# A change to a kernel

A Trainium2 kernel in Tile for eight cores. Each change is traced through the code before it is run; then its result is given, and at the end why.

## The inputs

From the reference program:

~~~python
D_MODEL = 1024
BATCH = 1
SEQ = 512
DEPTH = 1
CHUNK = 64
Q_BLOCK = 128
N_MEM = 256
MIX_WIDTH = D_MODEL
FOX_WIDTH = MIX_WIDTH // 2
HGRN_WIDTH = MIX_WIDTH - FOX_WIDTH
FOX_HEAD_DIM = 64
FOX_HEADS = FOX_WIDTH // FOX_HEAD_DIM
HGRN_KEY_DIM = 128
HGRN_HEADS = HGRN_WIDTH // HGRN_KEY_DIM
HGRN_VAL_DIM = HGRN_WIDTH // HGRN_HEADS
X_HEADS = 4
X_HEAD_DIM = D_MODEL // X_HEADS
D_FF = 4 * D_MODEL
EPS = 1e-6
SPLITS = (FOX_WIDTH, FOX_WIDTH, FOX_WIDTH, FOX_HEADS, HGRN_WIDTH, HGRN_WIDTH, HGRN_WIDTH, HGRN_WIDTH)
IN_COLS = sum(SPLITS)
kernel_name = "hymba_fox_hgrn2_memory_block"
_drawn_inputs = setup_float32
def setup_float32(seed: int = 0) -> dict:
    key = jax.random.key(0)
    ks = jax.random.split(key, 20)
    nrm = lambda k, shape, s: jax.random.normal(k, shape, jnp.float32) * s
    gain = lambda k, shape: 1.0 + 0.02 * jax.random.normal(k, shape, jnp.float32)
    return {
        "x": nrm(ks[0], (BATCH, SEQ, D_MODEL), 1.0),
        "mem": nrm(ks[1], (BATCH, N_MEM, D_MODEL), 1.0),
        "norm_mix_g": gain(ks[2], (DEPTH, D_MODEL)),
        "w_in": nrm(ks[3], (DEPTH, D_MODEL, IN_COLS), D_MODEL ** -0.5),
        "fox_f_bias": 1.0 + 0.1 * jax.random.normal(ks[4], (DEPTH, FOX_HEADS), jnp.float32),
        "hgrn_lb_logits": nrm(ks[5], (DEPTH + 1, HGRN_WIDTH), 0.1),
        "hgrn_norm_g": gain(ks[6], (DEPTH, HGRN_VAL_DIM)),
        "w_out": nrm(ks[7], (DEPTH, MIX_WIDTH, D_MODEL), MIX_WIDTH ** -0.5),
        "norm_x_g": gain(ks[8], (DEPTH, D_MODEL)),
        "norm_mem_g": gain(ks[9], (DEPTH, D_MODEL)),
        "w_xq": nrm(ks[10], (DEPTH, D_MODEL, D_MODEL), D_MODEL ** -0.5),
        "w_xkv": nrm(ks[11], (DEPTH, D_MODEL, 2 * D_MODEL), D_MODEL ** -0.5),
        "w_xo": nrm(ks[12], (DEPTH, D_MODEL, D_MODEL), D_MODEL ** -0.5),
        "norm_ff_g": gain(ks[13], (DEPTH, D_MODEL)),
        "w1": nrm(ks[14], (DEPTH, D_MODEL, D_FF), D_MODEL ** -0.5),
        "w2": nrm(ks[15], (DEPTH, D_FF, D_MODEL), D_FF ** -0.5),
        "final_norm_g": gain(ks[16], (D_MODEL,)),
    }
def setup_float32(seed=0):
    import zlib
    import numpy as np
    out = dict(_drawn_inputs(seed))
    spreads = {}
    factors = {'norm_mix_g': 3.644,
     'fox_f_bias': 2.781,
     'hgrn_lb_logits': 8.0,
     'hgrn_norm_g': 6.769,
     'norm_x_g': 8.0,
     'norm_mem_g': 8.0,
     'norm_ff_g': 11.574,
     'final_norm_g': 8.212}
    for name, (base, spread) in spreads.items():
        noise = np.random.default_rng([zlib.crc32(name.encode()), seed]).standard_normal(out[name].shape)
        drawn = base * np.exp(spread * noise) if base else spread * noise
        out[name] = __import__('jax').numpy.asarray(drawn.astype(out[name].dtype))
    for name, factor in factors.items():
        out[name] = (out[name] * factor).astype(out[name].dtype)
    return out
def setup_inputs():
    return {k: jnp.asarray(v).astype(jnp.bfloat16) for k, v in setup_float32(0).items()}
~~~

## The kernel

This version passes the check below. Parts that the changes do not touch are left out, as marked.

~~~python
import ml_dtypes
import numpy as np
from concourse import bass, mybir
from concourse.libnrt import PhysicalAddress, get_dma_mask_from_physical, logical_to_physical_core_id
BF = mybir.dt.bfloat16
HF = mybir.dt.float16
F32 = mybir.dt.float32
ACT = mybir.ActivationFunctionType
OP = mybir.AluOpType
AX = mybir.AxisListType
EPS = 1e-6
NEG = -1e30
CLAMP = -40.0
ENG = mybir.EngineType
POOL = [ENG.Pool]
LEVELS = (1, 2, 4, 8, 16, 32, 64)
def input_shard_spec():
    every = ("core_a", "core_b", "hbm")
    return {
        "x": (None, "hbm", None),
        "mem": (None, "hbm", None),
        "fox_f_bias": (None, every),
        "hgrn_lb_logits": (None, ("core_a", "core_b")),
        "w1": (None, None, ("core_b", "hbm")),
        "w2": (None, ("core_b", "hbm"), None),
    }
def const_table():
# ... lines 28 to 31 left out
    for w in LEVELS:
        ref = (t // (2 * w)) * 2 * w + w - 1
        first = (t % (2 * w)) < w
        ws.append(np.where(first, (s > t) & (s <= ref), (s > ref) & (s <= t)))
        same = (s // (2 * w)) == (t // (2 * w))
        masks.append((same & ((s % (2 * w)) < w) & ~first)[:, (t % (2 * w) >= w)[0]])
    blocks = [s <= t, s > t, s % 32 == t % 32, t > s] + ws
    cat = np.concatenate([np.broadcast_to(b, (128, 128)) for b in blocks], axis=1)
    return cat.astype(np.float32).astype(np.uint8), np.concatenate(masks, axis=1).astype(np.uint8)
def core_map(arm):
    me = arm.logical % 8
    base = arm.logical - me
    phys = [logical_to_physical_core_id(base + t, arm.node_id_4, trn_type="TRN2") for t in range(8)]
    return me, phys, [PhysicalAddress.from_phys(p) for p in phys]
def engine_split(me, phys, dests, per):
    legal = {t: get_dma_mask_from_physical(phys[me], phys[t]) for t in dests}
    taken, out = 0, {}
    for t in sorted(dests, key=lambda t: bin(legal[t]).count("1")):
        mine = [e for e in range(16) if (legal[t] & ~taken) >> e & 1]
        mine.sort(key=lambda e: sum(legal[u] >> e & 1 for u in dests))
        mine = mine[:per]
        assert len(mine) == per
        out[t] = mine
        taken |= sum(1 << e for e in mine)
    return out
def bits(es):
    return sum(1 << e for e in es)
def kernel(tc, ins, outs):
    with tc.manual_schedule():
        body(tc, ins, outs)
def body(tc, ins, outs):
    nc = tc.nc
    V, S, T, G, Y = nc.vector, nc.scalar, nc.tensor, nc.gpsimd, nc.sync
    out = outs[0]
    sync_dep = mybir.DependencyInfo(mybir.DependencyClass.Sync, mybir.DependencyReason.DATA)
    tables = const_table()
    table = nc.inline_tensor(tables[0], name="consts")
# ... lines 69 to 71 left out
    def act(o, i, f, **kw):
        return S.activation(o, i, f, **kw)
    with (
        tc.sbuf_pool(name="sb", bufs=1) as sb,
    ):
        def tile(shape, dt, name, tag=None):
            return sb.tile(shape, dt, name=name, tag=tag or name)
        xo_ = [tile([128, 8, 128], HF, f"xo{i}") for i in range(2)]
        xp_ = [tile([128, 8, 128], HF, f"xp{i}") for i in range(2)]
        mT = [tile([128, 8, 128], HF, f"mT{i}") for i in range(2)]
        kvK = tile([128, 8, 256], HF, "kvK")
        kvV = tile([128, 4, 2, 256], HF, "kvV")
# ... lines 84 to 90 left out
        IDN_ = tile([128, 128], BF, "IDN")
        IDN = IDN_[:]
# ... lines 93 to 95 left out
        NEGI = tile([128, 128], BF, "NEGI")
# ... lines 97 to 105 left out
        lbr = tile([128, 2, 128], BF, "lbr")
        fbias = tile([128, 1], BF, "fbias")
        flag = tile([128, 1], F32, "flag")
        chain = []
        def load(o, i, eng=None):
            return (eng or Y).dma_start(out=o, in_=i)
        def paced(o, i, depth, eng=None):
            d = (eng or Y).dma_start(out=o, in_=i)
            if len(chain) >= depth:
                tc.add_manual_dep(d.ins, chain[-depth].ins.name, sync_dep, reason="paced")
            chain.append(d)
        for j in range(2):
            load(xm[:, j, :], ins["x"][0, j * 128:(j + 1) * 128, :])
        load(IDN, identity[:, :], S)
        load(gains[0:8, :], ins["norm_mix_g"][0].rearrange("(k p) -> k p", p=128), S)
        for i, nm in enumerate(("norm_mem_g", "norm_x_g", "norm_ff_g")):
            load(gains[8 + i * 8:16 + i * 8, :], ins[nm][0].rearrange("(k p) -> k p", p=128), G)
        load(gains[32:33, :], ins["hgrn_norm_g"][:, :], G)
        load(mm_[:], ins["mem"][0])
        load(lbr[:], ins["hgrn_lb_logits"][:, :].unsqueeze(0).to_broadcast([128, 2, 128]), G)
        load(cu8[:], masks[:, :], G)
        load(fbias[:], ins["fox_f_bias"][:, :].to_broadcast([128, 1]), G)
        pid_sp = Y.partition_id()
        pid_pe = T.partition_id()
        pid_g = G.partition_id()
        load(flag[:], flags[bass.ds(pid_g, 1), :].to_broadcast([128, 1]), G)
        head = pid_sp // 2
        wr = ins["w_in"][0].rearrange("(k p) c -> p k c", p=128)
        wfox = wr[:, :, 0:1536].rearrange("p k (g c) -> p k g c", g=3)
        whg = wr[:, :, 1544:3592].rearrange("p k (g c) -> p k g c", g=4)
        def load_hg(i, depth):
            paced(win[:, :, 256 + i * 128:384 + i * 128], whg[:, :, i, bass.ds(head * 128, 128)], depth)
# ... lines 138 to 142 left out
        TRI, REV, SEL, MU = (cbf[:, i * 128:(i + 1) * 128] for i in range(4))
        WLV = cbf[:, 512:1408 - 0]
        MASK = cu8[:]
        S.preload_act_table_set("natural_log_exp_and_others")
        ONES_ = tile([128, 128], BF, "ONES")
        ONES = ONES_[:]
# ... lines 149 to 157 left out
        V.memset(ONES, 1.0)
        lrow = tile([128, 5, 128], F32, "lrow")
        G.tensor_tensor(lrow[:, 0, :], lbr[:, 0, :], lbr[:, 1, :], OP.subtract)
        G.tensor_scalar(lrow[:, 0, :], lrow[:, 0, :], CLAMP, None, OP.max)
        for g_ in gath[1:]:
            G.memset(g_[:].bitcast(F32), 0.0)
# ... lines 164 to 167 left out
        def rsqrt_act(o, i, n=128):
            act(o, i, ACT.Ln, bias=epsb[0:n])
            act(o, o, ACT.Exp, scale=-0.5)
        with tc.collective(
            replica_groups=[list(range(8))],
            shared_outs=[xp_[0][:], xp_[1][:], mT[1][:], kvK[:], kvV[:], mixT[:], mixH[:], hnq[0][:], hnq[1][:], yrecv[0][:], yrecv[1][:],
                         gath[0][:], gath[1][:], gath[2][:], r2q[:], kvx[:]],
            sems=17,
        ) as cc:
            s_x0, s_x1, s_m, s_k, s_v, s_fox, s_hg, s_hn, s_hn2, s_y0, s_y1, s_y2, s_g0, s_g1, s_g2, s_r, s_kx = cc.sems
            def dst(ap, pa, sem):
                return bass.Dst(ap, rid=pa.rid, pnc=pa.pnc, write_sem=sem.sem)
            def send_each(*moves):
                for arm in tc.SwitchCoreId(POOL, n=256):
                    me, phys, pas = core_map(arm)
                    for dests_of, per, src_of, dst_of, sem in moves:
                        dests = dests_of(me)
                        m = engine_split(me, phys, dests, per)
                        cc.remote_dma_fused([
                            bass.RemoteDMATransfer(dma_engine_mask=bits(m[t]), srcs=[src_of(me, t)],
                                                   dsts=[dst(dst_of(me, t), pas[t], sem)])
                            for t in dests])
            def send_all(*move):
                send_each(move)
            def part(t):
                return (t // 4 * 2 + t % 4 // 2) * 64
            def by_owner(ap):
                return ap.rearrange("p (o t x) -> p t o x", o=4, t=2)
            def by_time(ap):
                return ap.rearrange("p (t o x) -> p t o x", o=4, t=2)
            def quad(me):
                return [me - me % 4 + i for i in range(4)]
# ... lines 200 to 202 left out
            if True:
                def bank(name, dt=F32, shape=None):
                    return ps.tile(shape or [128, 512], dt, name=name, tag="g", bufs=4)
                psw = tc.psum_pool(name="psw", bufs=1)
                pw = psw.__enter__()
                def wide(name, dt=F32, shape=None):
                    return pw.tile(shape or [128, 1024], dt, name=name, tag="w", bufs=2)
                warm = wide("warm")
                def spin(n, o=None):
                    for _ in range(n):
                        T.matmul(warm[:, 0:512] if o is None else o, zer[:, 0:128], zer[:], start=True, stop=True)
                spin(7)
                gT = tile([128, 33], BF, "gT")
                scr = tile([128, 1024], BF, "scr")
                class Norm:
                    pass
                def norm_sq(src, nm):
                    c = Norm()
                    c.src, c.nm = src, nm
                    c.ms = tile([128, 3], F32, "ms" + nm)
                    act(scr[:, 0:640], src[:, 0:640], ACT.Square, scale=1.0 / 32, accum_out=c.ms[:, 0:1])
                    V.scalar_tensor_tensor(scr[:, 640:1024], src[:, 640:1024], 1.0 / 1024, src[:, 640:1024],
                                           OP.mult, OP.mult, accum_out=c.ms[:, 1:2])
                    V.tensor_scalar(c.ms[:, 1:2], c.ms[:, 1:2], EPS, None, OP.add)
                    return c
                def norm_rs(c):
                    act(c.ms[:, 2:3], c.ms[:, 0:1], ACT.Ln, bias=c.ms[:, 1:2])
                    act(c.ms[:, 2:3], c.ms[:, 2:3], ACT.Exp, scale=-0.5)
                def norm_xn(c):
                    c.xn = sb.tile([128, 1024], HF, name="xn" + c.nm, tag="xn", bufs=2)
                    V.tensor_scalar(c.xn[:], c.src, c.ms[:, 2:3], None, OP.mult)
                def norm_T(c):
                    c.pt = bank("pt" + c.nm, HF, [128, 8, 128])
                    for k in range(8):
                        T.transpose(c.pt[:, k, :], c.xn[:, k * 128:(k + 1) * 128], IDN16[:])
                def norm_ev(c, dst_, g):
                    return V.tensor_tensor(dst_[:], c.pt[:], g.unsqueeze(2).to_broadcast([128, 8, 128]), OP.mult)
                def send_pair(*moves):
                    send_each(*((lambda me: [me ^ 1], 16, lambda me, t, a=a: a[:], lambda me, t, b=b: b[:], sem)
                                for a, b, sem in moves))
                    for _, b, sem in moves:
                        cc.wait_inc(sem, 16, acquire=[b[:]])
                x0 = norm_sq(xm[:, 0, :], "x0")
                norm_rs(x0)
                x1 = norm_sq(xm[:, 1, :], "x1")
                norm_rs(x1)
                V.tensor_copy(IDN16[:], IDN)
                norm_xn(x0)
                gps = bank("gps", BF, [128, 33])
                T.transpose(gps[:], gains[:], IDN[0:33, 0:33])
                V.tensor_copy(gT[:], gps[:])
                gx, gff, ghg = gT[:, 16:24], gT[:, 24:32], gT[:, 32:33]
                msm = tile([128, 2], F32, "msm")
                act(scr[:], mm_[:], ACT.Square, scale=1.0 / 32, accum_out=msm[:, 0:1])
                rsqrt_act(msm[:, 1:2], msm[:, 0:1])
                act(lrow[:, 1, :], lrow[:, 0, :], ACT.Exp, scale=-1.0)
                act(lrow[:, 1, :], lrow[:, 1, :], ACT.Ln, bias=1.0)
                norm_T(x0)
                norm_xn(x1)
                spin(3)
                norm_T(x1)
                norm_ev(x0, xo_[0], gT[:, 0:8])
                m_ = Norm()
                m_.src, m_.nm, m_.ms = mm_[:], "m", None
                m_.xn = sb.tile([128, 1024], HF, name="xnm", tag="xn", bufs=2)
                V.tensor_scalar(m_.xn[:], mm_[:], msm[:, 1:2], None, OP.mult)
                g32 = tile([128, 8], F32, "g32")
                V.tensor_copy(g32[:], gps[:, 8:16])
                ev1 = norm_ev(x1, xo_[1], gT[:, 0:8])
                first = len(chain)
                for g_ in (2, 0, 1):
                    paced(win[:, :, g_ * 64:g_ * 64 + 64], wfox[:, :, g_, bass.ds(pid_sp * 64, 64)], 4)
                load_hg(3, 3)
                xkvr = ins["w_xkv"][0].rearrange("(k p) c -> p k c", p=128)
                paced(wkv[:], xkvr[:, :, bass.ds(pid_sp * 256, 256)], 3)
                def load_sq(dst_, nm, ks, depth=2):
                    r = ins[nm][0].rearrange("(k p) c -> p k c", p=128)
                    for k in ks:
                        paced(dst_[:, k:k + 2, :], r[:, k:k + 2, :], depth)
                load_sq(wout, "w_out", (0, 2, 4, 6), 3)
                load_sq(wxq, "w_xq", (0, 2), 3)
                tc.add_manual_dep(chain[first].ins, ev1.ins.name, sync_dep, reason="after the exchange")
                spin(2)
                norm_T(m_)
                def ev_m(ks):
                    for k in ks:
                        act(mT[0][:, k, :], m_.pt[:, k, :], ACT.Copy, scale=g32[:, k:k + 1])
                send_pair((xo_[0], xp_[0], s_x0), (xo_[1], xp_[1], s_x1))
                ev_m(range(8))
                V.tensor_tensor(lrow[:, 2, :], lrow[:, 0, :], lrow[:, 1, :], OP.add)
                act(lrow[:, 3:5, :], lrow[:, 1:3, :], ACT.Exp, scale=-1.0)
                fb32 = tile([128, 1], F32, "fb32")
                V.tensor_copy(fb32[:], fbias[:])
                G.tensor_copy(cbf[:], cbf_[:])
                lbrow = lrow[:, 3:4, :].to_broadcast([128, 2, 128])
                omrow = lrow[:, 4:5, :].to_broadcast([128, 2, 128])
                r0 = (pid_pe % 2) * 2
                r1 = r0 * -1 + 2
                sides = ((xo_, r0), (xp_, r1))
                def proj_tk(xt, o):
                    for k in range(8):
                        T.matmul(o, xt[:, k, :], win[:, k, 384:640], start=k == 0, stop=k == 7)
                class Chunk:
                    pass
                def chunk(nm):
                    c = Chunk()
                    c.tk = bank("tk" + nm, F32, [128, 2, 256])
                    c.it = tile([128, 2, 128], HF, "it" + nm)
                    c.lf = tile([128, 2, 128], HF, "lf" + nm)
                    c.kt = tile([128, 2, 128], HF, "kt" + nm)
                    c.zc, c.e, c.a, c.f = (tile([128, 2, 128], F32, f"w{nm}{i}") for i in range(4))
                    return c
                O = chunk("O")
                proj_tk(xo_[0], O.tk[:, 0, :])
                proj_tk(xo_[1], O.tk[:, 1, :])
                fmq = bank("fmq", F32, [128, 2, 128])
                for j in range(2):
                    for k in range(8):
                        T.matmul(fmq[:, j, :], win[:, k, 256:384], xo_[j][:, k, :], start=k == 0, stop=k == 7)
                fmq = fmq[:].rearrange("p a b -> p (a b)")
                kq = tile([128, 2, 256], HF, "kq")
                sgq = tile([128, 256], F32, "sgq")
                V.tensor_scalar(O.zc[:], O.tk[:, :, 0:128], CLAMP, None, OP.max)
                act(O.e[:], O.zc[:], ACT.Exp, scale=-1.0)
                act(O.a[:], O.e[:], ACT.Ln, bias=1.0)
                V.tensor_tensor(O.f[:], O.e[:], lbrow, OP.mult)
                G.tensor_tensor(O.zc[:], O.zc[:], O.a[:], OP.add)
                act(O.f[:], O.f[:], ACT.Ln, bias=1.0)
                act(O.it[:], O.tk[:, :, 128:256], ACT.Copy)
                V.tensor_scalar(sgq[:], fmq, CLAMP, None, OP.max)
                V.tensor_tensor(O.lf[:], O.f[:], O.a[:], OP.subtract)
                act(O.zc[:], O.zc[:], ACT.Exp, scale=-1.0)
                G.tensor_tensor(O.kt[:], O.zc[:], omrow, OP.mult)
                send_pair((mT[0], mT[1], s_m))
                pick = tile([128, 32], BF, "pick")
                G.tensor_copy(pick[:], IDN_[:, bass.ds(pid_g // 4 * 64 + pid_g % 4 // 2 * 32, 32)])
                tokB = tile([128, 2], BF, "tokB")
                tokW = tile([128, 2, 128], BF, "tokW")
                for j, c in enumerate((x0, x1)):
                    G.tensor_scalar(tokB[:, j:j + 1], c.ms[:, 2:3], 1.0, None, OP.min)
                    G.tensor_copy(tokW[:, j, :], tokB[:, j:j + 1].to_broadcast([128, 128]))
                G.tensor_scalar(NEGI[:], IDN, NEG, None, OP.mult)
                act(sgq[:], sgq[:], ACT.Exp, scale=-1.0)
                act(sgq[:], sgq[:], ACT.Ln, bias=1.0)
                P_ = chunk("P")
                proj_tk(xp_[0], P_.tk[:, 0, :])
                DA = wide("DA", F32, [128, 8, 128])
                DB = wide("DB", F32, [128, 8, 128])
# ... lines 351 to 357 left out
                EE = tile([128, 16, 128], HF, "EE")
                EA, EB = EE[:, 0:8, :], EE[:, 8:16, :]
                act(EA, DA[:], ACT.Exp)
                act(sgq[:], sgq[:], ACT.Exp, scale=-1.0)
                V.tensor_copy(kq[:, 0, :], ktp[:])
                act(EB, DB[:], ACT.Exp)
                proj_tk(xp_[1], P_.tk[:, 1, :])
                VF = bank("VF")
                vf = VF[:, 0:260].rearrange("p (j c) -> p j c", j=4)
# ... lines 367 to 373 left out
                def proj_qk(side):
                    xt, rr = side
                    for j in range(2):
                        for k in range(8):
                            T.matmul(qk[:, bass.ds((rr + j) * 128, 128)], win[:, k, 0:128], xt[j][:, k, :],
                                     start=k == 0, stop=k == 7)
                XK = tile([128, 15, 128], HF, "XK")
                XQ = tile([128, 15, 128], HF, "XQ")
                ATAB = tile([128, 2048], HF, "ATAB")
                X = {"kA": XK[:, 0:8, :], "kB": XK[:, 8:15, :], "qB": XQ[:, 0:8, :], "qA": XQ[:, 8:15, :]}
                def prod(eng, nm, E, o, which, cnt):
                    eng.tensor_tensor(X[nm], E[:, 0:cnt, :],
                                      kq[:, which:which + 1, o:o + 128].to_broadcast([128, cnt, 128]), OP.mult)
                prod(V, "kA", EA, 0, 0, 8)
                V.tensor_tensor(kq[:, 1, :], sgq[:], fmq, OP.mult)
                prod(V, "qA", EA, 0, 1, 7)
                V.tensor_scalar(P_.zc[:], P_.tk[:, :, 0:128], CLAMP, None, OP.max)
                act(P_.e[:], P_.zc[:], ACT.Exp, scale=-1.0)
                act(P_.a[:], P_.e[:], ACT.Ln, bias=1.0)
                fl = tile([128, 6, 4], F32, "fl")
                V.tensor_scalar(fl[:, 0, :], ffl, fb32[:], 0.0, OP.add, OP.min)
                V.tensor_scalar(fl[:, 5, :], ffl, fb32[:], -1.0, OP.add, OP.mult)
                V.scalar_tensor_tensor(fl[:, 1, :], ffl, fb32[:], fl[:, 5, :], OP.add, OP.min)
                act(fl[:, 2, :], fl[:, 1, :], ACT.Exp)
                act(fl[:, 3, :], fl[:, 2, :], ACT.Ln, bias=1.0)
                prod(V, "kB", EB, 128, 0, 7)
# ... lines 400 to 404 left out
                G.tensor_tensor(P_.f[:], P_.e[:], lbrow, OP.mult)
                G.tensor_tensor(P_.zc[:], P_.zc[:], P_.a[:], OP.add)
                Gps = {}
                def scores(nm, o):
                    Gp = wide("G" + nm)
                    T.matmul(Gp[:, 0:128], kq[:, 0, o:o + 128], kq[:, 1, o:o + 128], start=True, stop=True)
                    for l in range(7):
                        c = lev(l)
                        T.matmul(Gp[:, c.start:c.stop].rearrange("p (b w) -> p b w", w=LEVELS[l]), X["k" + nm][:, l, :],
                                 second(X["q" + nm][:, l, :], l), start=True, stop=True)
                    Gps[nm] = Gp
                def lev(l):
                    return slice(128 + l * 64, 192 + l * 64)
                def second(ap, l):
                    return ap.rearrange("p (b h w) -> p b h w", h=2, w=LEVELS[l])[:, :, 1, :]
                AT = {"A": ATAB[:, 0:576], "B": ATAB[:, 1024:1600]}
                def mask(nm):
                    V.tensor_tensor(AT[nm], Gps[nm][:, 0:576], MASK, OP.mult)
                def intra(nm, j, o):
                    T.matmul(o, O.it[:, j, :], AT[nm][:, 0:128], start=True, stop=False)
                    for l in range(7):
                        T.matmul(second(o, l), O.it[:, j, :],
                                 AT[nm][:, lev(l)].rearrange("p (b w) -> p b w", w=LEVELS[l]), start=False, stop=False)
                Fp = VF[:, 260:264]
                nFh = [tile([128, 4], BF, f"nFh{c}") for c in range(2)]
                dF = [tile([128, 4, 128], BF, f"dF{c}") for c in range(2)]
                def cumsum():
                    n = 0
                    for c in range(2):
                        T.matmul(Fp, TRI, flh[:, c, :], start=c == 0, stop=False)
                        for d in range(1, 4):
                            n += 1
                            T.matmul(Fp[:, d:4], ONES, flh[:, c, 0:4 - d], start=False, stop=n == 6)
                def diag(eng, c):
                    eng.tensor_tensor(dF[c][:], IDN.unsqueeze(1).to_broadcast([128, 4, 128]),
                                      nFh[c][:].unsqueeze(2).to_broadcast([128, 4, 128]), OP.mult)
                proj_qk(sides[0])
                proj_qk(sides[1])
                scores("A", 0)
                cumsum()
                V.tensor_scalar(nFh[0][:], Fp, -1.0, None, OP.mult)
                V.scalar_tensor_tensor(nFh[1][:], Fp, -1.0, nFh[0][:], OP.mult, OP.subtract)
                diag(G, 0)
                diag(V, 1)
                qT = tile([128, 512], HF, "qT")
                act(qT[:], qk[:], ACT.Copy, scale=0.125)
                act(kTz[0:64, :], qk[64:128, :], ACT.Copy)
                act(P_.f[:], P_.f[:], ACT.Ln, bias=1.0)
                act(P_.zc[:], P_.zc[:], ACT.Exp, scale=-1.0)
                act(P_.it[:], P_.tk[:, :, 128:256], ACT.Copy)
                act(vh[:, :, 0:64], vf[:, :, 0:64], ACT.Copy)
                G.tensor_tensor(P_.kt[:], P_.zc[:], omrow, OP.mult)
                V.tensor_tensor(P_.lf[:], P_.f[:], P_.a[:], OP.subtract)
                scores("B", 128)
                fmg = bank("fmg", F32, [128, 2, 128])
                for j in range(2):
                    for k in range(8):
                        T.matmul(fmg[:, j, :], win[:, k, 640:768], xo_[j][:, k, :], start=k == 0, stop=k == 7)
                fmg = fmg[:].rearrange("p a b -> p (a b)")
                sgg = tile([128, 256], F32, "sgg")
                gate = tile([128, 256], F32, "gate")
                V.tensor_scalar(sgg[:], fmg, CLAMP, None, OP.max)
                act(sgg[:], sgg[:], ACT.Exp, scale=-1.0)
                act(sgg[:], sgg[:], ACT.Ln, bias=1.0)
                def carry():
                    GX = bank("GX")
                    Dc = GX[:, 0:384].rearrange("p (a b) -> p a b", a=3)
                    T.matmul(Dc[:, 0, :], O.lf[:, 0, :], TRI, start=True, stop=True)
                    T.matmul(Dc[:, 1, :], REV, P_.lf[:, 0, :], start=True, stop=False)
                    T.matmul(Dc[:, 1, :], ONES, P_.lf[:, 1, :], start=False, stop=True)
                    T.matmul(Dc[:, 2, :], REV, P_.lf[:, 1, :], start=True, stop=True)
                    Gx = GX[:, 384:512]
                    T.matmul(Gx, X["kA"][:, 7, :], X["qB"][:, 7, :], start=True, stop=True)
                    act(EP[:], Dc[:, 1:3, :], ACT.Exp)
                    G.tensor_tensor(kdec[:], EP[:], P_.kt[:], OP.mult)
                    return Dc, Gx, GX[:, 0:128]
                def carry2(Dc, Gx, _):
                    act(Ei[:, 0, :], Dc[:, 0, :], ACT.Exp)
                    act(Eb[:], Dc[:, 0, 127:128], ACT.Exp)
                    act(ATx[:], Gx, ACT.Copy)
                    G.tensor_tensor(Xi[:, 0, :], Ei[:, 0, :], kq[:, 1, 0:128], OP.mult)
                    G.tensor_scalar(Xi[:, 1, :], X["qB"][:, 7, :], Eb[:], None, OP.mult)
                ATx = tile([128, 128], HF, "ATx")
                EP = tile([128, 2, 128], HF, "EP")
                Ei = tile([128, 2, 128], HF, "Ei")
                Eb = tile([128, 1], F32, "Eb")
                kdec = tile([128, 2, 128], HF, "kdec")
                Xi = tile([128, 2, 128], HF, "Xi")
                fs_ = [tile([128, 3], F32, f"fs{j}") for j in range(4)]
                P = [tile([128, (j + 1) * 128], HF, f"P{j}") for j in range(4)]
                pT = [tile([128, j + 1, 128], HF, f"pT{j}") for j in range(4)]
                s1s = {}
                def fox_s(j):
                    w = (j + 1) * 128
                    s1 = s1s[j] = bank(f"s1_{j}")
                    T.matmul(s1[:, 0:w], qT[:, j * 128:w], kTz[:, 0:w], start=True, stop=False)
                    for c in range(2):
                        T.matmul(s1[:, 0:w], ONES, dF[c][:, 0:j + 1, :], start=False, stop=False)
                    T.matmul(s1[:, j * 128:w], NEGI[:], MU, start=False, stop=True)
                def fox_e(j):
                    s1, w = s1s[j], (j + 1) * 128
                    V.tensor_reduce(fs_[j][:, 0:1], s1[:, 0:w], AX.X, OP.max, negate=True)
                    act(P[j][:], s1[:, 0:w], ACT.Exp, bias=fs_[j][:, 0:1], accum_out=fs_[j][:, 1:2])
                def fox_n(j, eng=V):
                    V.reciprocal(fs_[j][:, 2:3], fs_[j][:, 1:2])
                    eng.tensor_scalar(P[j][:], P[j][:], fs_[j][:, 2:3], None, OP.mult)
                def fox_t(j, eng):
                    ptp = bank(f"ptp{j}", HF, [128, 4, 128])
                    for i in range(j + 1):
                        T.transpose(ptp[:, i, :], P[j][:, i * 128:(i + 1) * 128], IDN16[:])
                    if eng is S:
                        act(pT[j][:], ptp[:, 0:j + 1, :], ACT.Copy)
                    else:
                        V.tensor_copy(pT[j][:], ptp[:, 0:j + 1, :])
                kps = wide("kps")[:, 0:512].rearrange("p (i b) -> p i b", i=2)
                def keys(i):
                    for j in range(2):
                        for k in range(8):
                            T.matmul(kps[:, i, j * 128:(j + 1) * 128], wkv[:, k, i * 128:(i + 1) * 128],
                                     mT[j][:, k, :], start=k == 0, stop=k == 7)
                Ssb = tile([128, 128], HF, "Ssb")
                osq = tile([128, 256], BF, "osq")
                og = tile([128, 256], F32, "og")
                ors = tile([128, 256], F32, "ors")
                rec = tile([128, 256], HF, "rec")
                ksend = tile([128, 2, 256], HF, "ksend")
                vsend = tile([128, 2, 256], HF, "vsend")
                fox_o = [tile([64, 256], HF, f"fox_o{i}") for i in range(2)]
                fox_s(3)
                cx = carry()
                Sp = cx[2]
                fox_e(3)
                carry2(*cx)
                mask("A")
                fox_s(2)
                fox_e(2)
                fox_s(1)
                fox_e(1)
                fox_n(3)
                for j in range(2):
                    T.matmul(Sp, kdec[:, j, :], P_.it[:, j, :], start=j == 0, stop=j == 1)
                fox_s(0)
                fox_e(0)
                act(sgg[:], sgg[:], ACT.Exp, scale=-1.0)
                act(Ssb[:], Sp, ACT.Copy, scale=flag[:])
                keys(0)
                act(ksend[:, 0, :], kps[:, 0, :], ACT.Copy)
                fox_n(2)
                fox_t(3, V)
                V.scalar_tensor_tensor(gate[:], fmg, ghg, sgg[:], OP.mult, OP.mult)
                fox_n(1, G)
                fox_n(0, G)
                mask("B")
                fox_t(2, S)
                keys(1)
                act(ksend[:, 1, :], kps[:, 1, :], ACT.Copy)
                fox_t(1, S)
                fox_t(0, V)
                Oh = wide("Oh")[:, 0:256]
                intra("A", 0, Oh[:, 0:128])
                T.matmul(Oh[:, 0:128], Ssb[:], Xi[:, 0, :], start=False, stop=True)
                intra("B", 1, Oh[:, 128:256])
                T.matmul(Oh[:, 128:256], O.it[:, 0, :], ATx[:], start=False, stop=False)
                T.matmul(Oh[:, 128:256], Ssb[:], Xi[:, 1, :], start=False, stop=True)
                vps = bank("vps", HF, [128, 2, 256])
                for j in range(2):
                    for i in range(2):
                        T.transpose(vps[:, j, i * 128:(i + 1) * 128], ksend[:, i, j * 128:(j + 1) * 128], IDN16[:])
                Of = [bank(f"Of{i}", F32, [128, 256]) for i in range(2)]
                for j in (3, 2, 1, 0):
                    for i in range(j + 1):
                        T.matmul(Of[j // 2][:, j % 2 * 128:j % 2 * 128 + 128], vh[:, i, :], pT[j][:, i, :],
                                 start=i == 0, stop=i == j)
                act(osq[:], Oh, ACT.Square)
                V.tensor_copy(vsend[:], vps[:])
                og_done = V.tensor_tensor(og[:], Oh, gate[:], OP.mult)
                act(by_owner(fox_o[0][:]), by_time(Of[0][0:64, :]), ACT.Copy)
                V.tensor_copy(by_owner(fox_o[1][:]), by_time(Of[1][0:64, :]))
                oms = bank("oms", F32, [128, 256])
                T.matmul(oms[:], ones128[:], osq[:], start=True, stop=True)
                rsqrt_act(ors[:], oms[:])
                rec_done = V.tensor_tensor(by_owner(rec[:]), by_time(og[:]), by_time(ors[:]), OP.mult)
                def to(me, phys, pas, src, dst_of, dests, per, sem):
                    m = engine_split(me, phys, dests, per)
                    cc.remote_dma_fused([
                        bass.RemoteDMATransfer(dma_engine_mask=bits(m[t]), srcs=[src(t)], dsts=[dst(dst_of(t), pas[t], sem)])
                        for t in dests])
                for arm in tc.SwitchCoreId(POOL, n=256):
                    a = core_map(arm)
                    me = a[0]
                    to(*a, lambda t: (ksend, vsend)[me // 4][:], lambda t: kvx[:], [me ^ 4], 8, s_kx)
                    to(*a, lambda t: fox_o[t % 2][:, part(t):part(t) + 64],
                       lambda t: mixT[me % 2 * 64:me % 2 * 64 + 64, me // 2, :], every, 2, s_fox)
                    to(*a, lambda t: rec[:, part(t):part(t) + 64], lambda t: mixH[:, me // 2, :],
                       [me % 2 + 2 * i for i in range(4)], 2, s_hg)
                cc.wait_inc(s_fox, 16, acquire=[mixT[:]])
                cc.wait_inc(s_hg, 8, acquire=[mixH[:]])
                cc.wait_inc(s_kx, 8, acquire=[kvx[:]])
                for arm in tc.SwitchCoreId(POOL, n=256):
                    a = core_map(arm)
                    me = a[0]
                    to(*a, lambda t: (ksend, kvx)[me // 4][:], lambda t: kvK[:, me % 4 * 2:me % 4 * 2 + 2, :],
                       quad(me), 4, s_k)
                    to(*a, lambda t: (kvx, vsend)[me // 4][:], lambda t: kvV[:, me % 4, :, :], quad(me), 4, s_v)
                cc.wait_inc(s_k, 16, acquire=[kvK[:]])
                cc.wait_inc(s_v, 16, acquire=[kvV[:]])
                psw.__exit__(None, None, None)
                first = len(chain)
                load_sq(wxq, "w_xq", (4,), 3)
                def load_1(dst_, nm, k, depth):
                    paced(dst_[:, k, :], ins[nm][0, k * 128:k * 128 + 128, :], depth)
                load_1(wxq, "w_xq", 6, 2)
                load_1(wxq, "w_xq", 7, 2)
                load_1(wxo, "w_xo", 0, 2)
                tc.add_manual_dep(chain[-1].ins, rec_done.ins.name, sync_dep, reason="after the exchange")
# ... lines 620 to 622 left out
                w1 = [tile([128, 2, 1024], BF, f"w1_{t}", t) for t in ("EE", "XK", "XQ", "ATAB")]
                r = ins["w1"][0].rearrange("(k p) c -> p k c", p=128)
                for k in range(4):
                    paced(w1[k][:], r[:, 2 * k:2 * k + 2, :], 3 if k < 2 else 2)
                xq_load = chain[-2]
                w2 = [tile([128, 4, 1024], BF, "w2a", "win"), tile([128, 4, 1024], BF, "w2b", "wkv")]
                w2r = ins["w2"][0].rearrange("(k p) c -> p k c", p=128)
                def load_w2(ks):
                    for k in ks:
                        paced(w2[k // 4][:, k % 4:k % 4 + 2, :], w2r[:, k:k + 2, :], 2)
                gq_ = ins["final_norm_g"][:].rearrange("(q c) -> q c", q=4)
                for q in range(4):
                    load(gfin[q * 32:q * 32 + 32, :], gq_[q:q + 1, :].to_broadcast([32, 256]), G)
            pmc = tc.psum_pool(name="pm", bufs=1)
            pm = pmc.__enter__()
            h = [pm.tile([128, 4, 64], F32, name=f"h{i}", tag=f"h{i}", bufs=1) for i in range(2)]
            dummy = pm.tile([128, 512], F32, name="dummy", tag="y", bufs=1)
            hres = pm.tile([128, 2, 256], F32, name="hres", tag="r", bufs=1)
            def spin(n):
                for _ in range(n):
                    T.matmul(dummy[:], zer[:, 0:128], zer[:], start=True, stop=True)
# ... lines 644 to 649 left out
            for tt in range(2):
                T.matmul(srow[:, tt * 32:tt * 32 + 32], tokW[:, tt, :], pick[:], start=True, stop=True)
                for hp in range(2):
                    T.matmul(stok[hp * 64 + tt * 32:hp * 64 + tt * 32 + 32, :], pick[:], tokB[:, tt:tt + 1],
                             start=True, stop=True)
            spin(7)
            sg = [tile([128, 4, 64], F32, f"sg{i}") for i in range(2)]
            for i in range(2):
# ... lines 658 to 661 left out
            def add_h(w, kx, last, again=False):
                for i in range(2):
                    for j, (k, x_) in enumerate(kx):
                        for n_ in range(i * 4, i * 4 + 4):
                            T.matmul(h[i][:, n_ % 4, :], w[:, k, n_ * 128:(n_ + 1) * 128], x_, start=False,
                                     stop=last and j == len(kx) - 1 and n_ % 4 == 3, skip_group_check=again)
            add_h(wout, [(k, mixT[:, k, :]) for k in range(4)], False)
            add_h(wout, [(4 + k, mixH[:, k, :]) for k in range(4)], True)
            def squares(nm):
                sq = [tile([128, 4, 64], BF, f"sq{nm}{i}") for i in range(2)]
                for i in range(2):
                    act(sq[i][:], h[i][:], ACT.Square, scale=1.0 / 32)
                return sq
            hx = [tile([128, 4, 64], HF, f"hx{i}") for i in range(2)]
# ... lines 676 to 680 left out
            for i in range(2):
                for k in range(8):
                    for n_ in range(i * 4, i * 4 + 4):
                        T.matmul(qp[i][:, n_ % 4, :], wxq[:, k, n_ * 128:(n_ + 1) * 128], hx[k // 4][:, k % 4, :],
                                 start=k == 0 and n_ % 4 == 0, stop=k == 7 and n_ % 4 == 3)
                act(xq[i][:], qp[i][:], ACT.Copy, scale=1.0 / 16)
            msx = bank("msx", F32, [128, 1])
            for hp in range(2):
# ... lines 689 to 707 left out
            for hi in range(2):
                V.tensor_reduce(nmx[hi][:], sc[hi][:], AX.X, OP.max, negate=True)
                V.tensor_tensor(nmx[hi][:], nmx[hi][:], rho[:], OP.mult)
                act(pexp[hi][:], sc[hi][:], ACT.Exp, bias=nmx[hi][:], scale=rho[:], accum_out=ssum[hi][:])
            spin(4)
            for hi in range(2):
                V.reciprocal(rs[hi][:], ssum[hi][:])
# ... lines 715 to 718 left out
                if hi == 0:
                    act(pTx[hi][:], ptp[:], ACT.Copy)
                else:
                    V.tensor_copy(pTx[hi][:], ptp[:])
            spin(1)
            for hi in range(2):
                op_ = bank(f"op{hi}", F32, [128, 4, 64])
# ... lines 726 to 730 left out
                if hi == 0:
                    act(xo[hi][:], op_[:], ACT.Copy)
                else:
                    V.tensor_copy(xo[hi][:], op_[:])
            spin(1)
            add_h(wxo, [((j // 2 * 2 + hi) * 2 + j % 2, xo[hi][:, j, :]) for hi in range(2) for j in range(4)], True, True)
            for i in range(2):
                hn2_done = V.tensor_tensor(hnq[i][:, 0], h[i][:],
                                           gff[:, i * 4:i * 4 + 4].unsqueeze(2).to_broadcast([128, 4, 64]), OP.mult)
            def others(me):
                return [me ^ i for i in range(1, 4)]
# ... lines 742 to 751 left out
            r2 = tile([32, 2], F32, "r2")
            V.tensor_scalar(r2[:], msf[:], EPS, None, OP.add)
            V.reciprocal(r2q[0:32, :], r2[:])
            send_all(others, 5, lambda me, t: r2q[0:32, :], lambda me, t: r2q[(me ^ t) * 32:(me ^ t) * 32 + 32, :], s_r)
            cc.wait_inc(s_r, 15, acquire=[r2q[:]])
            load_w2((0, 2, 4, 6))
            tc.add_manual_dep(xq_load.ins, hn2_done.ins.name, sync_dep, reason="after the exchange")
            for i in range(2):
                act(h3[:, i * 4:i * 4 + 4, :], h[i][:], ACT.Copy)
            selF = tile([128, 128], F32, "selF")
            V.tensor_copy(selF[:], SEL)
            for q in range(4):
                for tt in range(2):
                    for i in range(2):
                        T.matmul(hres[q * 32:q * 32 + 32, tt, i * 128:(i + 1) * 128],
                                 h3[:, q * 2 + i, tt * 32:tt * 32 + 32], IDN16[:],
                                 start=tt == 0 and i == 0, stop=False, skip_group_check=True)
            spin(7)
            u = tile([128, 8, 2, 128], BF, "u")
            ups = {}
            def up(f, ks):
                if f not in ups:
                    ups[f] = bank(f"up{f}", F32, [128, 2, 256])
                for i in range(2):
                    for k in ks:
                        T.matmul(ups[f][:, i, :].rearrange("p (t r b) -> p t r b", t=2, r=4),
                                 w1[k // 2][:, k % 2, (f + i) * 128:(f + i + 1) * 128],
                                 hnq[k // 4][:, :, k % 4, :].rearrange("p r (t b) -> p t r b", t=2),
                                 start=k == 0 and i == 0, stop=k == 7 and i == 1)
                if ks[-1] == 7:
                    ur = sb.tile([128, 2, 256], F32, name=f"ur{f}", tag="ur", bufs=2)
                    act(ur[:], ups[f][:], ACT.Relu)
                    V.tensor_tensor(u[:, f:f + 2].rearrange("p f t b -> p f (t b)"), ur[:], ur[:], OP.mult)
            for ks in (range(2), range(2, 4), range(4, 8)):
                for f in (0, 2, 4, 6):
                    up(f, ks)
            ysend = [tile([128, 1024], BF, f"ysend{i}", t) for i, t in enumerate(("dF0", "lrow"))]
            fin = [tile([128, 256], BF, f"fin{i}") for i in range(2)]
            def mm_y(yp, tt, c0, c1, fs):
                for f in fs:
                    T.matmul(yp[:, 0:c1 - c0], u[:, f, tt, :], w2[f // 4][:, f % 4, c0:c1], start=f == 0, stop=f == 7)
            y = [bank(f"y{i}") for i in range(2)]
            for fs in (range(4), range(4, 6), range(6, 8)):
                for c in range(2):
                    mm_y(y[c], 0, c * 512, c * 512 + 512, fs)
            act(ysend[0][:, 0:512], y[0][:], ACT.Copy, scale=r2q[:, 0:1])
            V.tensor_scalar(ysend[0][:, 512:1024], y[1][:], r2q[:, 0:1], None, OP.mult)
            def scatter(tt, qs, per):
                def run(me, phys, pas, sem):
                    dests = quad(me)
                    m = engine_split(me, phys, dests, 4)
                    cc.remote_dma_fused([
                        bass.RemoteDMATransfer(
                            dma_engine_mask=bits(m[t][i * per:i * per + per]),
                            srcs=[ysend[tt][(t ^ me) * 32:(t ^ me) * 32 + 32, q * 256:q * 256 + 256]],
                            dsts=[dst(yrecv[tt][q * 32:q * 32 + 32, me % 4, :], pas[t], sem)])
                        for t in dests for i, q in enumerate(qs)])
                return run
            def in_arms(*runs):
                for arm in tc.SwitchCoreId(POOL, n=256):
                    me, phys, pas = core_map(arm)
                    for run, sem in runs:
                        run(me, phys, pas, sem)
# ... lines 815 to 817 left out
            mm_y(y10, 1, 0, 512, range(8))
            act(ysend[1][:, 0:512], y10[:], ACT.Copy, scale=r2q[:, 1:2])
            for c in range(2):
                yl = bank(f"y11{c}", F32, [128, 256])
                mm_y(yl, 1, 512 + c * 256, 768 + c * 256, range(8))
                if c == 0:
                    act(ysend[1][:, 512:768], yl[:], ACT.Copy, scale=r2q[:, 1:2])
                else:
                    V.tensor_scalar(ysend[1][:, 768:1024], yl[:], r2q[:, 1:2], None, OP.mult)
# ... lines 827 to 829 left out
            def combine(tt):
                for s_ in range(4):
                    T.matmul(hres[:, tt, :], IDN, yrecv[tt][:, s_, :], start=False, stop=s_ == 3, skip_group_check=True)
            def finish(tt):
                ssq = tile([128, 2], F32, f"ssq{tt}")
                act(scr[:, 0:256], hres[:, tt, :], ACT.Square, scale=1.0 / 32, accum_out=ssq[:, 0:1])
                tot = bank(f"tot{tt}", F32, [128, 1])
                T.matmul(tot[:], selF[:], ssq[:, 0:1], start=True, stop=True)
                rsqrt_act(ssq[:, 1:2], tot[:])
                return V.scalar_tensor_tensor(fin[tt][:], hres[:, tt, :], ssq[:, 1:2], gfin[:], OP.mult, OP.mult)
# ... lines 840 to 860 left out
            cc.wait_inc(s_g0, 64, acquire=[gath[0][:]])
            first = Y.dma_start(out=outr[0], in_=gath[0][:])
            combine(1)
            tc.add_manual_dep(first.ins, finish(1).ins.name, sync_dep, reason="after the last exchange")
# ... lines 865 to 871 left out
~~~

## The check

Each version is built for the chip and then run in the instruction-level simulator with its race detector on. The run must end, and the outputs must be finite and agree with the reference within bounds. A version can fail by a data race, a semaphore race, a deadlock, NaN or inf, wrong values, a read of memory that it has not written, or a refusal by the build. The simulator fills memory that was never written with NaN and refuses most reads of bytes that still belong to an earlier tile. Tile gives a tile its slot at its first write; tiles of one tag take their slots in the order in which the code first writes them, while other ready work may be reordered; a deadlock over slots is found when the kernel is built. The race detector takes semaphore waits and drains, with what follows from them, as order. Queue order serves between TensorE's matmuls and transposes, except in the row-tile case below; on another engine it does not order a compute instruction's write after an earlier compute instruction's read, whatever the distance. It also counts as data races, when nothing orders them, two engines on one PSUM bank and 32-partition quadrant, reads included; two matmuls from different row tiles of one tiling mode into one bank and quadrant; and two Pool instructions in which different Q7 cores both read or both write the same 16 partitions, the cores being counted from each operand's start partition. A wait on an engine's compute instruction covers its earlier compute instructions. Most reads of SBUF or PSUM bytes last written under another tensor's name are refused, padding included.

## Change 1, to the kernel above

~~~diff
--- before.py
+++ after.py
@@ -269,6 +269,17 @@
                 g32 = tile([128, 8], F32, "g32")
                 V.tensor_copy(g32[:], gps[:, 8:16])
                 ev1 = norm_ev(x1, xo_[1], gT[:, 0:8])
+                spin(2)
+                norm_T(m_)
+                def ev_m(ks):
+                    for k in ks:
+                        act(mT[0][:, k, :], m_.pt[:, k, :], ACT.Copy, scale=g32[:, k:k + 1])
+                send_pair((xo_[0], xp_[0], s_x0), (xo_[1], xp_[1], s_x1))
+                ev_m(range(8))
+                V.tensor_tensor(lrow[:, 2, :], lrow[:, 0, :], lrow[:, 1, :], OP.add)
+                act(lrow[:, 3:5, :], lrow[:, 1:3, :], ACT.Exp, scale=-1.0)
+                fb32 = tile([128, 1], F32, "fb32")
+                fb_done = V.tensor_copy(fb32[:], fbias[:])
                 first = len(chain)
                 for g_ in (2, 0, 1):
                     paced(win[:, :, g_ * 64:g_ * 64 + 64], wfox[:, :, g_, bass.ds(pid_sp * 64, 64)], 4)
@@ -281,18 +292,7 @@
                         paced(dst_[:, k:k + 2, :], r[:, k:k + 2, :], depth)
                 load_sq(wout, "w_out", (0, 2, 4, 6), 3)
                 load_sq(wxq, "w_xq", (0, 2), 3)
-                tc.add_manual_dep(chain[first].ins, ev1.ins.name, sync_dep, reason="after the exchange")
-                spin(2)
-                norm_T(m_)
-                def ev_m(ks):
-                    for k in ks:
-                        act(mT[0][:, k, :], m_.pt[:, k, :], ACT.Copy, scale=g32[:, k:k + 1])
-                send_pair((xo_[0], xp_[0], s_x0), (xo_[1], xp_[1], s_x1))
-                ev_m(range(8))
-                V.tensor_tensor(lrow[:, 2, :], lrow[:, 0, :], lrow[:, 1, :], OP.add)
-                act(lrow[:, 3:5, :], lrow[:, 1:3, :], ACT.Exp, scale=-1.0)
-                fb32 = tile([128, 1], F32, "fb32")
-                V.tensor_copy(fb32[:], fbias[:])
+                tc.add_manual_dep(chain[first].ins, fb_done.ins.name, sync_dep, reason="after the exchange")
                 G.tensor_copy(cbf[:], cbf_[:])
                 lbrow = lrow[:, 3:4, :].to_broadcast([128, 2, 128])
                 omrow = lrow[:, 4:5, :].to_broadcast([128, 2, 128])
@@ -463,7 +463,9 @@
                 fmg = fmg[:].rearrange("p a b -> p (a b)")
                 sgg = tile([128, 256], F32, "sgg")
                 gate = tile([128, 256], F32, "gate")
-                V.tensor_scalar(sgg[:], fmg, CLAMP, None, OP.max)
+                fsb = tile([128, 256], F32, "fsb")
+                act(fsb[:], fmg, ACT.Copy)
+                V.tensor_scalar(sgg[:], fsb[:], CLAMP, None, OP.max)
                 act(sgg[:], sgg[:], ACT.Exp, scale=-1.0)
                 act(sgg[:], sgg[:], ACT.Ln, bias=1.0)
                 def carry():
@@ -541,24 +543,24 @@
                 fox_s(1)
                 fox_e(1)
                 fox_n(3)
+                fox_s(0)
                 for j in range(2):
                     T.matmul(Sp, kdec[:, j, :], P_.it[:, j, :], start=j == 0, stop=j == 1)
-                fox_s(0)
                 fox_e(0)
-                act(sgg[:], sgg[:], ACT.Exp, scale=-1.0)
                 act(Ssb[:], Sp, ACT.Copy, scale=flag[:])
                 keys(0)
                 act(ksend[:, 0, :], kps[:, 0, :], ACT.Copy)
                 fox_n(2)
+                fox_n(1)
                 fox_t(3, V)
-                V.scalar_tensor_tensor(gate[:], fmg, ghg, sgg[:], OP.mult, OP.mult)
-                fox_n(1, G)
-                fox_n(0, G)
+                fox_n(0)
                 mask("B")
                 fox_t(2, S)
+                fox_t(1, S)
+                act(sgg[:], sgg[:], ACT.Exp, scale=-1.0)
+                G.scalar_tensor_tensor(gate[:], fsb[:], ghg, sgg[:], OP.mult, OP.mult)
                 keys(1)
                 act(ksend[:, 1, :], kps[:, 1, :], ACT.Copy)
-                fox_t(1, S)
                 fox_t(0, V)
                 Oh = wide("Oh")[:, 0:256]
                 intra("A", 0, Oh[:, 0:128])
~~~

### Trace

**Step 1. The hunks, in order.**
- Hunk 1, added block: `spin(2)`, `norm_T(m_)`, `send_pair` for xo/xp, `ev_m(range(8))`, the `lrow` add and exp, and the `fb32` copy now precede the paced loads from `chain[first]` on. The copy is kept as `fb_done`. It touches bank `ptm` (tag g), `warm`, mT[0], lrow, fb32, s_x0 and s_x1.
- Hunk 2, removed block: the same lines leave their old place. The manual dependency of `chain[first]` now names `fb_done` instead of `ev1`.
- Hunk 3: a new tile `fsb` [128,256] F32; ScalarE copies `fmg` into it, and the clamp reads `fsb`.
- Hunk 4: `fox_s(0)` goes before the Sp matmuls. The third `sgg` activation and the `gate` product go later, and `gate` moves to `G` reading `fsb`. `fox_n(1)` and `fox_n(0)` move to VectorE. `fox_t(1, S)` goes before `keys(1)`.

**Step 2. Does the new dependency close a cycle?** `chain[first]`, a win load on `Y`, waits for `fb_done` on VectorE. What can VectorE wait for up to there? The `lrow` add reads `lrow[:, 0, :]` (written by Pool from the lbr load) and `lrow[:, 1, :]` (written by ScalarE's Exp and Ln). The `fb32` copy reads `fbias`, loaded from the Pool queue at the start. `ev1` needs `ptx1` and `gT`. None of these reads win, wkv, wout or wxq, which the held loads write. Pool's send needs xo_[0] and xo_[1], also independent of the loads. The peer sends its own xo from the same point, so neither core needs the other's weights first. No cycle arises.

**Step 3. Does the later wait lose an order that `ev1` gave?** `fb_done` is a VectorE compute instruction after `ev1`, and a wait on an engine's compute instruction covers its earlier compute instructions. The paced loads behind chain[first] still get their `chain[-depth]` waits, and all issue from `Y`, so the first of them holds back the issue of the rest. They write different slices, so no completion order between them is needed. Order is gained here, not lost.

**Step 4. Moved across a core switch.** `send_pair` holds a `SwitchCoreId(POOL)`, and the paced loads with `bass.ds(pid_sp * 64, 64)` now come after it. Is the value still good? `pid_sp` is taken on `Y`, and the switch names only Pool. The later `wxq` loads, dependent on `rec_done`, show a manual dependency reaching a load across two switches, and `r0 = (pid_pe % 2) * 2` a core id used after one. `fb_done` and the load both come after this switch, so the edge itself crosses nothing.

**Step 5. Reads in the moved block.** `norm_T(m_)` reads `m_.xn`, written just above; `ev_m` reads `g32`, copied from `gps[:, 8:16]` above; `fbias` and `lrow` are written earlier. `fb32` is first read in the `fl` lines, still later. Tag g is first written here as gps, ptx0, ptx1, ptm: the same order as before, because the loads allocate no PSUM. mT[0] is complete before `send_pair((mT[0], mT[1], s_m))`. Increments on s_x0 and s_x1 are unchanged: 16 from one pair transfer each, matched by the waits of 16.

**Step 6. The new tile.** `act(fsb[:], fmg, ACT.Copy)` writes all 256 columns before the clamp and the gate read them. ScalarE may read fp32 PSUM, and the output is in SBUF. Values are copied fp32 to fp32, so `sgg` and `gate` get the same inputs. `fmg` now has one reader, ScalarE, after the 16 matmuls, so its bank loses its VectorE readers and no new pair of engines meets there. The growth is 1 KiB per partition; the full SBUF total cannot be formed from the printed lines.

**Step 7. Tag g around the moved `fox_s(0)`.** First writes run fmg, s1_3, GX, s1_2, s1_1, s1_0, ptp3, ptp2, ptp1, ptp0, vps, Of0, Of1, oms, over four slots.
- At s1_1: fmg, s1_3, GX and s1_2 have been taken. fmg is released by the fsb copy, and s1_3 by `fox_e(3)`.
- At s1_0: the other of those two slots serves.

GX remains live, because Sp is `GX[:, 0:128]`. Does s1_0 need GX to go? No: fmg and s1_3 cover s1_1 and s1_0. ptp3 follows `fox_e(2)` or the Ssb copy, neither of which waits on ptp3. The old text kept fmg to the gate; now pressure falls. By oms, the ptp slots have been evacuated. No slot deadlock.

**Step 8. Sp's overwrite.** Sp's columns are those of `Dc[:, 0, :]`, read by ScalarE for Ei and Eb in `carry2`, which is still earlier. ATx reads Gx there too. Sp's first matmul has start=True and clears the bank's bits, not its data; Dc and Gx are finished groups. Moving `fox_s(0)` in front only delays Sp, and s1_0 is another bank.

**Step 9. Engine order in hunk 4.** ScalarE now runs: fox_e(0), Ssb, ksend 0, the ptp2 copy, the ptp1 copy, `sgg` Exp, ksend 1. TensorE runs: s1_0, Sp, keys(0), transposes 3, 2, 1, keys(1), transpose 0, intra. fox_t(1) needs `fox_n(1)` on VectorE, which needs fox_e(1). fox_t(3)'s copy on VectorE is before `fox_n(0)` but waits only for P3, written by fox_n(3), and for TensorE. `fox_n(0)` precedes `fox_t(0, V)`. `mask("B")` needs GB, already computed; it releases GB's wide slot for Oh. kps took GA's slot after `mask("A")`. VectorE's `og` waits for Pool's gate, which needs only fsb, gT and sgg. No chain returns to its start.

**Step 10. Is the Pool product legal and ordered?** `G.scalar_tensor_tensor(gate[:], fsb[:], ghg, sgg[:], OP.mult, OP.mult)`: fsb, sgg, gT and gate all lie in SBUF, so the Trainium skill's PSUM rule (GpSimd cannot touch PSUM) is respected; this is what fsb is for. All start at partition 0, so the Q7 cores keep their own 16 partitions, and none of the inputs was written by a preceding Pool instruction. ScalarE writes sgg and fsb and VectorE writes gT, with Tile's waits between. `ghg` is a bf16 [128,1] scalar. The Trainium skill's pointer-scalar dtype rule is given for VectorE; for this form on Pool it does not say, so some risk of refusal remains. Contention with VectorE on the shared port costs time only.

**Step 11. Moved normalisation.** P0 and P1 were scaled on Pool and now on VectorE, with the reciprocal on VectorE as well, each with an F32 pointer scalar. A Pool/VectorE handover disappears; the transposes still wait on the writer. Step 7's release order is unaffected, since s1 is not read here.

**Step 12. Forecast.** No place gives a fault from the printed lines. The riskiest new access is the Pool gate product; its operands are closed by `act(fsb[:], fmg, ACT.Copy)`, which puts the PSUM data in SBUF, and by the `sgg` Exp directly ahead. What remains is a build refusal over that instruction's form, or over 1 KiB of space. The version is expected to pass.

Verdict before the run: it passes the check (chance of passing: 82 in 100).

### Result

The version was refused by the build.

~~~text
ValueError: I-1436: Engine Pool is invalid for TensorScalarPtr instruction. Must be DVE. A scalar_tensor_tensor runs only on the Vector engine (DVE), and the compiler refuses the program. Use nc.vector.scalar_tensor_tensor
~~~

## Trying a fix

The message says that scalar_tensor_tensor, built as a TensorScalarPtr instruction, is refused on engine Pool and must run on DVE. The change brought this about by turning the `gate` product from `V.scalar_tensor_tensor` into `G.scalar_tensor_tensor`. Copying `fmg` to `fsb` cures only the PSUM access, and Step 10 feared the scalar's dtype, not the instruction's engine. The repair issues this product on VectorE. Keeping it after the `sgg` Exp and reading `fsb` preserves the later place and the early release of the `fmg` bank. Two Pool instructions could also form it, but they would bring a bf16 pointer scalar or mixed inputs on Pool. Every other printed scalar_tensor_tensor is already on `V`, so no second place needs mending.

~~~diff
--- before.py
+++ after.py
@@ -559,5 +559,5 @@
                 fox_t(1, S)
                 act(sgg[:], sgg[:], ACT.Exp, scale=-1.0)
-                G.scalar_tensor_tensor(gate[:], fsb[:], ghg, sgg[:], OP.mult, OP.mult)
+                V.scalar_tensor_tensor(gate[:], fsb[:], ghg, sgg[:], OP.mult, OP.mult)
                 keys(1)
                 act(ksend[:, 1, :], kps[:, 1, :], ACT.Copy)
~~~

VectorE accepted this form with the same `ghg` scalar before the change. The product now follows `mask("B")` and waits for ScalarE's `sgg` Exp behind the ptp1 copy; that copy needs only `fox_n(1)`, which VectorE issues earlier, so no cycle forms. `og` follows on the same engine. Left over are the 1 KiB of `fsb` in an unknown space total and any fault that the refusal hid in the moved blocks; both look unlikely. Chance of passing: 86 in 100.

The patched version passed the check.

The pass confirms that the product builds on VectorE and that the moves kept from the change pass with it, though the patched version was not run on a chip. The patch cures the fault and gives up only the move of `gate` to Pool. Two Pool instructions need not bring a bf16 scalar or mixed inputs: an F32 copy of `gps[:, 32:33]`, made like `g32`, avoids both. The ptp1 copy does not need "only" `fox_n(1)`, but also `T.transpose(ptp[:, i, :]`.

## Why change 1 failed

The rule that a `scalar_tensor_tensor` runs only on the Vector engine comes from the message. In the passing kernel the same product was issued on `V`, and that engine protected it. Moving the data from `fmg` into `fsb` meets the rule that GpSimd cannot touch PSUM, but leaves the instruction's form unchanged, and the form is what is refused. No timing or value enters.

On a chip. The build refuses this version, so no program exists and nothing reaches a chip.

The trace in hindsight. Step 10 went wrong. It quoted the refused line and asked whether it was legal, then tested memory, start partitions and the pointer scalar's dtype. Whether Pool has this instruction at all was never asked separately from the operands. The step left "some risk of refusal", tied to the scalar's dtype, and step 12 kept a refusal over the instruction's form as a residual risk while forecasting a pass.

The printed code gave a strong hint. Every printed `scalar_tensor_tensor` in the passing kernel is on `V`, and Pool's printed elementwise work is `tensor_tensor`, `tensor_scalar`, `tensor_copy` and `memset`. That pattern is no proof, but it should have outweighed the clean operand check.

The trace named no second fault, and the patched version keeps the moves that the slot and dependency steps judged safe. Three details are false. Step 6 says that no new pair of engines meets in the bank of `fmg`; before the change only VectorE read `fmg`, so TensorE writing and ScalarE reading is a new pair there, ordered by Tile's wait for the matmuls. Step 4 says the later `wxq` loads depend on `rec_done`; the printed edge is on `chain[-1]`, which is the load `load_1(wxo, "w_xo", 0, 2)`, issued after them. Step 7 lists Of0 before Of1; the loop `for j in (3, 2, 1, 0)` writes `Of[j // 2]`, so Of1 is written first and takes its slot first.

To carry over. When a change moves an instruction from VectorE to Pool, check that Pool accepts that instruction form, separately from whether its operands lie in SBUF. A `scalar_tensor_tensor` must stay on VectorE or be split into forms that Pool runs.
